# A change to a kernel

A Trainium2 kernel in Tile. Each change is traced through the code before it is run; then its result is given, and at the end why.

## The inputs

From the reference program:

~~~python
D_MODEL = 1024
BATCH = 1
SEQ = 256
DEPTH = 1
MEM_TOKENS = 256
EPS = 1e-6
MLA_HEADS = 8
MLA_NOPE = 64
MLA_ROPE = 32
MLA_V = 64
MLA_Q_RANK = 256
MLA_KV_RANK = 128
ROPE_BASE = 10000.0
Q_BLOCK = 128
HY_WIDTH = D_MODEL - MLA_HEADS * MLA_V
HY_ORDER = 2
HY_DIRS = 2
HY_BANDS = 16
HY_EMB = 1 + 2 * HY_BANDS
HY_FFN = 64
HY_TARGET = 1e-2
HY_FAST_PCT = 0.3
HY_SLOW_PCT = 1.5
OFF_Q = 0
OFF_KV = OFF_Q + MLA_Q_RANK
OFF_KR = OFF_KV + MLA_KV_RANK
OFF_HY = OFF_KR + MLA_ROPE
IN_COLS = OFF_HY + 3 * HY_WIDTH
MEM_HEADS = 4
MEM_HEAD_DIM = D_MODEL // MEM_HEADS
N_GROUPS = 4
EXPERTS_PER_GROUP = 8
TOP_K_IN_GROUP = 2
D_EXPERT = 256
D_MIX = D_MODEL
D_LRU = D_MIX // 2
D_ATTN = D_MIX - D_LRU
N_LRU_BLOCKS = 8
LRU_BLOCK = D_LRU // N_LRU_BLOCKS
CONV_WIDTH = 4
LRU_C = 8.0
N_HEADS = 8
HEAD_DIM = D_ATTN // N_HEADS
MOBA_BLOCK = 256
MOBA_TOPK = 3
Q_CHUNK = 32
REL_BUCKETS = 32
REL_MAX_DIST = 128
N_EXPERTS = N_GROUPS * EXPERTS_PER_GROUP
EXPERT_TOPK = 2
MOE_ROWS = 128
N_MOD = 6
def setup_inputs(seed=0):
    out = dict(first_inputs(seed))
    for name, value in second_inputs(seed + 1).items():
        if name != "x":
            out[name + "_2"] = value
    return out
def setup_inputs(seed=0):
    import zlib
    import numpy as np
    out = dict(_drawn_inputs(seed))
    spreads = {}
    factors = {'q_norm_g': 2.975,
     'hy_freq': 5.737,
     'attn_out_g': 3.166,
     'hy_out_g': 2.954,
     'cross_norm_g': 8.0,
     'mem_norm_g': 5.685,
     'ffn_norm_g': 3.702,
     'b_route_group': 7.656,
     'b_route_expert': 4.25,
     'final_norm_g': 20.798,
     'b_ada_2': 3.617,
     'conv_b_2': 8.0,
     'w_gate_a_2': 3.259,
     'b_gate_a_2': 64.0,
     'b_gate_x_2': 23.312,
     'rel_bias_2': 2.814,
     'norm_lru_g_2': 94.589,
     'norm_attn_g_2': 79.118,
     'ln1_b_2': 2.69,
     'b_router_group_2': 38.42,
     'b_router_expert_2': 60.756,
     'ln2_b_2': 2.76}
    for name, (base, spread) in spreads.items():
        noise = np.random.default_rng([zlib.crc32(name.encode()), seed]).standard_normal(out[name].shape)
        drawn = base * np.exp(spread * noise) if base else spread * noise
        out[name] = __import__('jax').numpy.asarray(drawn.astype(out[name].dtype))
    for name, factor in factors.items():
        out[name] = (out[name] * factor).astype(out[name].dtype)
    return out
~~~

## The kernel

This version passes the check below. Parts that the changes do not touch are left out, as marked.

~~~python
import math
from contextlib import ExitStack
import numpy as np
import concourse.bass as bass
import concourse.tile as tile
from concourse import mybir
F32 = mybir.dt.float32
F32R = mybir.dt.float32r
BF16 = mybir.dt.bfloat16
I32 = mybir.dt.int32
AF = mybir.ActivationFunctionType
ALU = mybir.AluOpType
AX = mybir.AxisListType
PSUM = bass.MemoryType.PSUM
P = 128
S = 256
D = 1024
TT = S // P
KD = D // P
EPS = 1e-6
MODS = (0, 1, 2, 3, 4, 5)
GATES = (2, 5)
LN_EPS = 1e-5
HY = 512
NE = 32
ALPHA = 2.0 ** 0.25
PC = {}
def _pc_layout():
    off = 0
    def add(name, n):
        nonlocal off
        PC[name] = (off, n)
        off += n
    add("mixg", 8)
    add("memg", 8)
    add("crossg", 8)
    add("ffng", 8)
    add("ffngp", 8)
    add("qg", 2)
    add("kvg", 1)
    add("convw0", 12)
    add("convw1", 12)
    add("convw2", 12)
    add("convb", 12)
    add("skip", 8)
    add("attng", 4)
    add("hyg", 4)
    add("hb1", 1)
    add("hf0", 1)
    add("hb2", 1)
    add("hf1", 1)
    add("negt", 2)
    add("c", 8)
    add("cw2", 16)
    add("cb2", 4)
    add("ba2", 4)
    add("bx2", 4)
    add("lam2", 4)
    add("nlru2", 4)
    add("nattn2", 4)
    for j in (0, 1, 3, 4):
        add(f"mod{j}", 8)
    for j in (3, 4):
        add(f"mod{j}p", 8)
    return off
NPC = _pc_layout()
CS = {"ident": (0, 128), "ones": (128, 128), "tri": (256, 128), "iota": (384, 128), "iota8": (512, 8), "onec": (520, 8),
      "iota1": (528, 128), "trii": (656, 32), "anti": (688, 128)}
NCS = 816
def _col(v):
    return np.ascontiguousarray(np.asarray(v).reshape(-1, P).T)
def _consts():
# ... lines 73 to 94 left out
    t = np.arange(S, dtype=np.float64)
    th = 2 * np.pi * np.mod(np.outer(t, 2 * np.arange(P) + 1), 1024) / 1024
    ff = np.concatenate([np.cos(th), -np.sin(th)], 1)
    ffp = np.ascontiguousarray(ff.reshape(P, 2, 2, P)).astype(f32)
# ... lines 99 to 116 left out
def _chunks_cols(w, width):
    k, c = w.shape[0] // P, w.shape[1]
    return np.ascontiguousarray(w.reshape(k, P, c // width, width).transpose(2, 1, 0, 3)).reshape(c // width, P, k * width)
def _chunks_rows(w, ks):
    k, c = w.shape[0] // P, w.shape[1]
    return np.ascontiguousarray(w.reshape(k // ks, ks, P, c).transpose(0, 2, 1, 3)).reshape(k // ks, P, ks * c)
def prep(inp):
# ... lines 124 to 131 left out
    def put(name, cols):
        o, n = PC[name]
        assert cols.shape[1] == n, name
        pc[: cols.shape[0], o : o + n] = cols
# ... lines 136 to 154 left out
    for j in (0, 1, 3, 4):
        put(f"mod{j}", _col(g["b_ada_2"][0].reshape(6, D)[j]))
    for j in (3, 4):
        put(f"mod{j}p", g["b_ada_2"][0].reshape(6, D)[j].reshape(P, 8))
    put("cw2", _col(g["conv_w_2"][0]))
    put("cb2", _col(g["conv_b_2"][0]))
# ... lines 161 to 190 left out
    def router(wg, we):
        r = np.concatenate([wg, we], 1)
        return np.ascontiguousarray(r.reshape(KD, P, 36).transpose(1, 0, 2))
# ... lines 194 to 204 left out
    a["wada"] = g["w_ada_2"][0].reshape(4, 2, P, 6, D).transpose(3, 0, 2, 1, 4).reshape(6, 4, P, 2048)
    a["bada"] = g["b_ada_2"].reshape(6, 4, 256)
    w2 = g["w_in_2"][0]
    a["win2"] = _chunks_cols(w2[:, :2048], 256)
    a["wv2"] = _chunks_rows(w2[:, 2048:], 4)
    def blockdiag(m):
        o = np.zeros((P, 4, P), np.float32)
        for n in range(8):
            r = (n % 2) * 64
            o[r : r + 64, n // 2, r : r + 64] = m[n]
        return o
# ... lines 216 to 222 left out
class Kern:
    def __init__(self, tc, d, ctx):
        self.tc, self.nc, self.d = tc, tc.nc, d
        self.cst = ctx.enter_context(tc.tile_pool(name="cst", bufs=1))
        self.sm = ctx.enter_context(tc.tile_pool(name="sm", bufs=2))
        self.psp = ctx.enter_context(tc.tile_pool(name="psp", bufs=1, space=PSUM))
        self.rings, self.turn, self.nsplit = [], 0, 0
    def open_ring(self, ctx, name, bufs, side="left"):
        pool = ctx.enter_context(self.tc.tile_pool(name=name, bufs=bufs, side=side, reuse_waits="tile"))
        ring = {"pool": pool, "used": [-1] * bufs, "next": 0, "name": name}
        self.rings.append(ring)
        ctx.callback(self.rings.remove, ring)
    def ps(self, name="ps"):
        return self.psp.tile([P, 512], F32, tag="ps", name=name, bufs=5)
    def pq(self, name):
        return self.psp.tile([P, 512], F32, tag="pq", name=name, bufs=3)
    def big(self, i, name, dt=F32):
        return self.cst.tile([P, 2048], dt, tag=f"b{i}", name=name)
    def tokens(self, b):
        return b.rearrange("p (t d) -> p t d", t=TT)
    def w(self, src, name="w", among=None, but=()):
        ring = min((r for r in self.rings if r["name"] in (among or r["name"]) and r["name"] not in but), key=lambda r: r["used"][r["next"]])
        ring["used"][ring["next"]] = self.turn
        ring["next"] = (ring["next"] + 1) % len(ring["used"])
        self.turn += 1
        t = ring["pool"].tile([P, 2048], F32, tag="w", name=name)
        n = src.shape[1]
        self.nc.sync.dma_start(t[:, :n], src)
        return t
    def c(self, name):
        o, n = CS[name]
        return self.cs[:, o : o + n]
    def p(self, name, i=0, n=1):
        o, _ = PC[name]
        return self.pc[:, o + i : o + i + n]
    def mm(self, out, lhsT, rhs, start, stop):
        return self.nc.tensor.matmul(out, lhsT, rhs, start=start, stop=stop)
    def mm3(self, out, lhsT, rhs, start, stop):
        (lh, ll), (rh, rl) = lhsT, rhs
        self.mm(out, lh, rh, start, False)
        self.mm(out, lh, rl, False, False)
        self.mm(out, ll, rh, False, stop)
    def tr(self, out, in_):
        n = in_.shape[0]
        return self.nc.tensor.transpose(out, in_, self.c("ident")[:n, :n])
    def rsqrt(self, src, mul, add, n, name):
        V = self.nc.vector
        v = self.sm.tile([P, n], F32, tag=f"rv{n}", name=name + "v")
        V.tensor_scalar(v, src, float(mul), float(add), ALU.mult, ALU.add)
        ih = self.sm.tile([P, n], I32, tag=f"ri{n}", name=name + "i")
        V.tensor_scalar(ih, v.bitcast(I32), 1, None, ALU.logical_shift_right)
        yi = self.sm.tile([P, n], I32, tag=f"ry{n}", name=name + "y", bufs=6)
        V.tensor_scalar(yi, ih, -1.0, 1597463007.0, ALU.mult, ALU.add)
        y = yi.bitcast(F32)
        a = self.sm.tile([P, n], F32, tag=f"ra{n}", name=name + "a")
        for _ in range(3):
            V.tensor_tensor(a, y, y, ALU.mult)
            V.scalar_tensor_tensor(a, a, -0.5, v, ALU.mult, ALU.mult)
            V.scalar_tensor_tensor(y, a, 1.5, y, ALU.add, ALU.mult)
        return y
    def bcast(self, ps_out, col):
        for t in range(TT):
            dg = self.sm.tile([P, P], F32, tag="diag", name="dg", bufs=2)
            self.nc.vector.tensor_scalar(dg, self.c("ident"), col[:, t : t + 1], None, ALU.mult)
            self.mm(ps_out[:, t * P : (t + 1) * P], self.c("ones"), dg, True, True)
    def sumsq(self, src, name):
        o = self.sm.tile([P, TT], F32, tag="ssq", name=name, bufs=4)
        for t in range(TT):
            j = self.sm.tile([P, D], BF16, tag="junk", name="junk", bufs=1)
            self.nc.scalar.activation(j, src[:, t, :], AF.Square, accum_out=o[:, t : t + 1])
        return o
    def colsum(self, out, sq):
        for t in range(TT):
            self.mm(out[:, t : t + 1], sq[:, t * P : (t + 1) * P], self.c("onec")[:, 0:1], True, True)
    def split(self, wt, half, pool):
        src = wt[:, half * 1024 : (half + 1) * 1024]
        hi, lo = (pool.tile([P, 1024], F32R, tag="w" + n, name="w" + n, bufs=3) for n in ("hi", "lo"))
        self.nc.scalar.copy(hi, src)
        self.nsplit += 1
        eng = self.nc.gpsimd if self.nsplit % 3 == 0 else self.nc.vector
        eng.tensor_tensor(lo, src, hi.bitcast(F32), ALU.subtract)
        return hi, lo
    def split_act(self, ps, hi, lo, scale, bias=None):
        A, V = self.nc.scalar, self.nc.vector
        if bias is None:
            A.activation(hi, ps, AF.Copy, scale=scale)
            V.scalar_tensor_tensor(lo, ps, scale, hi.bitcast(F32), ALU.mult, ALU.subtract)
        else:
            t = self.sm.tile([P, S], F32, tag="spl", name="spl", bufs=2)
            A.activation(t, ps, AF.Identity, scale=scale, bias=bias)
            V.tensor_copy(hi, t)
            V.tensor_tensor(lo, t, hi.bitcast(F32), ALU.subtract)
    def gemm_t(self, wt, src, pool):
        ph = self.ps()
        for half in range(2):
            hi, lo = (z.rearrange("p (k c) -> p k c", k=4) for z in self.split(wt, half, pool))
            for kk in range(4):
                k = 4 * half + kk
                for j in range(2):
                    cols = slice(j * P, (j + 1) * P)
                    self.mm3(ph[:, j * S : (j + 1) * S], (hi[:, kk, cols], lo[:, kk, cols]), (src[0][:, k, :], src[1][:, k, :]), k == 0 and j == 0, k == KD - 1 and j == 1)
        return ph
    def gemm_tok(self, srcT, wsrc, ks, pool, k0=0):
        pm = [[self.ps(f"pm{t}{n}") for n in range(2)] for t in range(TT)]
        for c, sw in enumerate(wsrc):
            wt = self.w(sw)
            for kk in range(2):
                hi, lo = self.split(wt, kk, pool)
                k = 2 * c + kk
                for t in range(TT):
                    toks = slice(t * P, (t + 1) * P)
                    for n in range(2):
                        cols = slice(n * 512, (n + 1) * 512)
                        self.mm3(pm[t][n], (srcT[0][:, k0 + k, toks], srcT[1][:, k0 + k, toks]), (hi[:, cols], lo[:, cols]), k == 0, k == ks - 1)
        return pm
    def softmax_rows(self, ps, out, scale=None):
        nc = self.nc
        pv = ps.rearrange("p (t k) -> p t k", t=TT)
        nm = self.sm.tile([P, TT], F32, tag="nm", name="nm", bufs=4)
# ... lines 342 to 344 left out
        sm = self.sm.tile([P, TT], F32, tag="smx", name="smx", bufs=4)
# ... lines 346 to 351 left out
    def probs_t(self, p, pt):
        ps = self.pq("pst")
        for kt in range(TT):
            for qt in range(TT):
                self.tr(ps[:, kt * S + qt * P : kt * S + (qt + 1) * P], p[:, qt, kt * P : (kt + 1) * P])
        self.nc.scalar.copy(pt.rearrange("p a b -> p (a b)"), ps)
    def halves(self, b):
        return b.rearrange("p (k t) -> p k t", k=KD)
    def phase_a(self, c1, c2, after_first_part):
        nc, d, tc = self.nc, self.d, self.tc
        V, A, G = nc.vector, nc.scalar, nc.gpsimd
        pl = c1.enter_context(tc.tile_pool(name="pa1", bufs=1))
        pr = c2.enter_context(tc.tile_pool(name="pa", bufs=1, side="right"))
        def L(shape, name, dt=F32, tag=None, bufs=1):
            return pl.tile(shape, dt, tag=tag or name, name=name, bufs=bufs)
        def R(shape, name, dt=F32, tag=None, bufs=1):
            return pr.tile(shape, dt, tag=tag or name, name=name, bufs=bufs)
        def big(i, name, dt=F32):
            return pr.tile([P, 2048], dt, tag=f"q{i}", name=name)
        zc = L([33, 384], "zc", tag="vv")
        zt, hw1, hw2 = zc[:, 0:256], zc[:, 256:320], L([64, 64], "hw2")
        xt = big(4, "xt")
        nc.sync.dma_start(xt, d["xt"].rearrange("p k t -> p (k t)"))
        for t, n in ((zt, "zt"), (hw1, "hw1"), (hw2, "hw2")):
            nc.scalar.dma_start(t, d[n])
        xt = self.halves(xt)
        xl, xh = (self.halves(self.big(i, n, F32R)) for i, n in ((1, "xl"), (2, "xh")))
        win = [self.w(d["win"][0])]
        nc.sync.dma_start(self.cs, d["cs"])
        win += [self.w(d["win"][1]), self.w(d["win"][2])]
        dec, hw3 = big(0, "dec"), big(2, "hw3")[:65, :]
        nc.sync.dma_start(hw3, d["hw3"])
        nc.sync.dma_start(dec, d["decay"].to_broadcast([P, 2048]))
        ff, gg = L([P, 2, 2, P], "ff"), L([P, 2, 2, P], "gg")
        rope = L([P, 3 * S], "rope")
        nc.sync.dma_start(ff, d["ff"])
        win.append(self.w(d["win"][3]))
        nc.sync.dma_start(rope, d["rope"])
        self.scratch = lambda name: L([P, 512], name, tag="od")
        self.ada, self.ada_tiles, self.ada_next = self.conditioning(), [], 0
        filler = self.filler
# ... lines 393 to 441 left out
        self.colsum(ps[:, 0:TT], sxk)
        rx = self.rsqrt(ps[:, 0:TT], 1.0 / D, EPS, TT, "rx")
        phs.append(self.gemm_t(win[1], xs, pr))
        rxb = L([P, S], "rxb")
# ... lines 446 to 450 left out
        hyena_in(1, 10, phs[1])
        nc.sync.dma_start(gg, d["gg"])
        nc.sync.dma_start(self.x, d["x"].rearrange("(t p) d -> p t d", p=P))
        self.router_weights()
        self.bias_rows(pl)
# ... lines 456 to 506 left out
        rx2 = self.sm.tile([P, TT], F32, name="rx2")
        V.tensor_tensor(rx2, rx, rx, ALU.mult)
        vq = self.sm.tile([P, 4], F32, name="vq")
        V.scalar_tensor_tensor(vq[:, 0:2], pcol[:, 0:2], 0.5, rx2, ALU.mult, ALU.mult)
        V.tensor_tensor(vq[:, 2:4], pcol[:, 2:4], rx2, ALU.mult)
        rqk = self.rsqrt(vq, 1.0 / P, EPS, 4, "rqk")
        rq = self.sm.tile([P, TT], F32, name="rq")
        V.scalar_tensor_tensor(rq, rqk[:, 0:2], 96.0 ** -0.5, rx, ALU.mult, ALU.mult)
        rkv = self.sm.tile([P, TT], F32, name="rkv")
# ... lines 516 to 518 left out
        def squares(src_ps, key, first):
            q = L([P, S], "sqt", bufs=2)
            if first:
                accs[key] = L([P, S], "sqa" + key, tag="tkr" if key == "h" else "rxb")
                A.activation(accs[key], src_ps, AF.Square)
            else:
                A.activation(q, src_ps, AF.Square)
                G.tensor_tensor(accs[key], accs[key], q, ALU.add)
# ... lines 527 to 604 left out
        mraw, sqm = mm_[:, 0], mm_[:, 1]
        nc.sync.dma_start(mraw, d["memt"].rearrange("p k t -> p (k t)"))
        memt = self.halves(mraw)
        def scores(h):
            ph = self.pq("psc")
            for t in range(TT):
                self.mm(ph[:, t * S : (t + 1) * S], qt[:, h, t * P : (t + 1) * P], kt[:, h, :], True, True)
            e = R([P, TT, S], "e", bufs=3)
            self.softmax_rows(ph, e)
            return e
        def flip(e):
            pt = R([P, TT * S], "pt", bufs=3).rearrange("p (a b) -> p a b", a=TT)
            self.probs_t(e, pt)
            return pt
        def values(h, pts):
            po = self.pq("po")
            for k in range(TT):
                for j in range(2):
                    self.mm(po[64 * j : 64 * j + 64, :S], vv[:, k, (h + j) * 64 : (h + j + 1) * 64], pts[j][:, k, :], k == 0, k == 1)
            squares(po[:, :S], "a", h == 0)
            self.split_act(po[:, :S], mixh[:, h // 2, :], mixl[:, h // 2, :], self.p("attng", h // 2))
        def memory():
            A.activation(sqm, mraw, AF.Square)
            V.tensor_reduce(sms, sqm.rearrange("p (k t) -> p t k", k=KD), AX.X, ALU.add)
            for k in range(KD):
                g = self.p("memg", k)
                A.activation(mh[:, k, :], memt[:, k, :], AF.Copy, scale=g)
                V.scalar_tensor_tensor(ml[:, k, :], memt[:, k, :], g, mh[:, k, :].bitcast(F32), ALU.mult, ALU.subtract)
# ... lines 633 to 645 left out
        self.colsum(pcol[:, 0:2], sms)
        rm = self.rsqrt(pcol[:, 0:2], 1.0 / D, EPS, TT, "rm")
        pb = self.ps()
        self.bcast(pb, rm)
# ... lines 650 to 653 left out
        self.colsum(pcol[:, 2:4], accs["a"])
        rha = self.rsqrt(pcol[:, 0:4], 1.0 / HY, EPS, 4, "rha")
        def project(half, r):
            pm = self.gemm_tok((mixh, mixl), [d["wout"][2 * half + c] for c in range(2)], 4, pr, 4 * half)
            for t in range(TT):
                for n in range(2):
                    xs_ = self.x[:, t, n * 512 : (n + 1) * 512]
                    V.scalar_tensor_tensor(xs_, pm[t][n], r[:, t : t + 1], xs_, ALU.mult, ALU.add)
        mk = self.halves(big(2, "mk"))
        def mem_keys(c):
            ph = self.gemm_t(self.w(d["wmk"][c]), (mh, ml), pr)
            V.tensor_tensor(mk[:, 2 * c : 2 * c + 2, :], ph.rearrange("p (j t) -> p j t", j=2),
                            rmb.rearrange("p (j t) -> p j t", j=1).broadcast_to([P, 2, S]), ALU.mult)
# ... lines 667 to 673 left out
        mem_keys(3)
        rc = self.rsqrt(self.sumsq(self.x, "sx1"), 1.0 / D, EPS, TT, "rc")
        rc16 = self.sm.tile([P, TT], F32, name="rc16")
        V.tensor_scalar(rc16, rc, 1.0 / 16.0, None, ALU.mult)
        self.transposed(self.x, lambda k: (xh[:, k, :], xl[:, k, :]), lambda k: (self.p("crossg", k), None))
        mv = big(0, "mv").rearrange("p (t d) -> p t d", t=TT)
        pm = self.gemm_tok((mh, ml), [d["wmv"][c] for c in range(4)], KD, pr)
        for t in range(TT):
            for n in range(2):
                A.activation(mv[:, t, n * 512 : (n + 1) * 512], pm[t][n], AF.Copy, scale=rm[:, t : t + 1])
        mq = self.halves(big(1, "mq"))
        oh_ = self.halves(big(3, "oh", F32R))
        ol_ = self.halves(big(4, "ol", F32R))
        def queries(c):
            ph = self.gemm_t(self.w(d["wmq"][c]), (xh, xl), pr)
            A.copy(mq[:, 2 * c : 2 * c + 2, :].rearrange("p j t -> p (j t)"), ph)
        def cross_scores(h):
            ph = self.pq("psc")
            for t in range(TT):
                for k in range(2):
                    self.mm(ph[:, t * S : (t + 1) * S], mq[:, 2 * h + k, t * P : (t + 1) * P], mk[:, 2 * h + k, :], k == 0, k == 1)
            e = R([P, TT, S], "e", bufs=3)
            self.softmax_rows(ph, e, rc16)
            return e
        def cross_values(h, pt):
            po = self.pq("po")
            for j in range(2):
                for k in range(TT):
                    self.mm(po[:, j * S : (j + 1) * S], mv[:, k, h * 256 + j * P : h * 256 + (j + 1) * P], pt[:, k, :], k == 0, k == 1)
            hi, lo = (z[:, 2 * h : 2 * h + 2, :].rearrange("p j t -> p (j t)") for z in (oh_, ol_))
            A.copy(hi, po)
            V.tensor_tensor(lo, po, hi.bitcast(F32), ALU.subtract)
        queries(0)
        queries(1)
        e = cross_scores(0)
        pm = None
        for h in range(4):
            if h + 2 < 4:
                queries(h + 2)
            pt = flip(e)
            if h < 3:
                e = cross_scores(h + 1)
            cross_values(h, pt)
        pm = self.gemm_tok((oh_, ol_), [d["wmo"][c] for c in range(4)], KD, pr)
        for t in range(TT):
            for n in range(2):
                xs_ = self.x[:, t, n * 512 : (n + 1) * 512]
                V.tensor_tensor(xs_, pm[t][n], xs_, ALU.add)
    def transposed(self, src, dst, affine, plain=None):
        A = self.nc.scalar
        for kk in range(4):
            ph = self.ps()
            for j in range(2):
                for t in range(TT):
                    k = 2 * kk + j
                    self.tr(ph[:, j * S + t * P : j * S + (t + 1) * P], src[:, t, k * P : (k + 1) * P])
            for j in range(2):
                k = 2 * kk + j
                g, b = affine(k)
                pj = ph[:, j * S : (j + 1) * S]
                if plain is None:
                    hi, lo = dst(k)
                    self.split_act(pj, hi, lo, g, b)
                elif b is None:
                    A.activation(plain(k), pj, AF.Copy, scale=g)
                else:
                    A.activation(plain(k), pj, AF.Identity, scale=g, bias=b)
    def conditioning(self):
        nc, d = self.nc, self.d
        G = nc.gpsimd
        sc = self.cst.tile([P, KD], F32, name="sc")
        nc.scalar.activation(sc, self.p("c", 0, 8), AF.Silu)
        self.modd = self.tc.dram_tile([6, D], F32, name="modd")
        cz = self.cst.tile([P, KD, 32], F32, name="cz")
        G.memset(cz, 0.0)
        G.tensor_copy(cz[:, :, 0], sc)
        yield
        for j in MODS:
            pm = self.ps("pada")
            if j in GATES:
                bada = self.scratch("bada")
                nc.gpsimd.dma_start(bada[:4, :256], d["bada"][j])
            for k in range(KD):
                if k % 2 == 0:
                    wt = self.ada_tiles.pop(0)
                for q in range(4):
                    rows = slice(32 * q, 32 * q + 32)
                    if j in GATES and k == 0:
                        self.mm(pm[rows, :256], self.c("ident")[:4, q : q + 32], bada[:4, :256], True, False)
                    c0 = (k % 2) * D + q * 256
                    self.mm(pm[rows, :256], cz[:, k, :], wt[:, c0 : c0 + 256], j not in GATES and k == 0, k == KD - 1)
                if k in (1, 3, 5):
                    yield
            part = self.scratch("part")
            nc.scalar.copy(part[:, :256], pm[:, :256])
            nc.gpsimd.dma_start(self.modd[j : j + 1].rearrange("o (q n) -> (o q) n", q=4), part.rearrange("(q r) n -> q r n", r=32)[:, 0, :256])
            yield
    def ada_load(self, n):
        for _ in range(n):
            j, c = divmod(self.ada_next, 4)
            self.ada_next += 1
            self.ada_tiles.append(self.w(self.d["wada"][MODS[j], c]))
    def ada_run(self, n):
        for _ in range(n):
            next(self.ada)
    def filler(self, n):
        for _ in range(n):
            self.ada_load(1)
            self.ada_run(1)
    def mod(self, j):
        return self.modd[j : j + 1, :]
    def mod_cols(self, t, j, natural):
        src = self.mod(j)
        if natural:
            self.nc.sync.dma_start(t, src.rearrange("o (p k) -> (o p) k", k=KD))
        else:
            with self.nc.allow_non_contiguous_dma(reason="a thousand words"):
                self.nc.sync.dma_start(t, src.rearrange("o (k p) -> (o p) k", p=P))
        self.nc.vector.tensor_tensor(t, t, self.p(f"mod{j}p" if natural else f"mod{j}", 0, KD), ALU.add)
    def bias_rows(self, pool):
        nc, d = self.nc, self.d
        rel = pool.tile([33, 8], F32, name="rel")
        ohb = pool.tile([33, 384], F32, tag="od", name="ohb")
        nc.gpsimd.memset(rel[32:33, :], -1.0e30)
        nc.scalar.dma_start(rel[0:32, :], d["relb"])
        nc.scalar.dma_start(ohb, d["oh"])
        ph = self.ps()
        self.mm(ph[:8, :384], rel, ohb, True, True)
        bd = pool.tile([8, 384], F32, tag="sq", name="bd")
        nc.vector.tensor_copy(bd, ph[:8, :384])
        self.bdd = self.tc.dram_tile([8, 384], F32, name="bdd")
        nc.scalar.dma_start(self.bdd, bd)
    def before_b(self, pool):
        nc, d = self.nc, self.d
        V, A = nc.vector, nc.scalar
        def T(shape, name):
            return pool.tile(shape, F32, name=name)
        self.bda, self.bdx = T([P, 4, P], "bda"), T([P, 4, P], "bdx")
        nc.sync.dma_start(self.bda, d["bda"])
        nc.sync.dma_start(self.bdx, d["bdx"])
        self.fg = T([P, D], "fg")
        nc.sync.dma_start(self.fg, d["fg"].to_broadcast([P, D]))
        self.sh1, self.sc1 = T([P, KD], "sh1"), T([P, KD], "sc1")
        self.mod_cols(self.sh1, 0, False)
        self.mod_cols(self.sc1, 1, False)
        V.tensor_scalar(self.sc1, self.sc1, 1.0, None, ALU.add)
        base = self.bdd[0:8, 0:384]
        flip = self.big(1, "flip").rearrange("p (b h k) -> p b h k", b=2, h=8)
        for b, off in ((0, 0), (1, P)):
            nc.gpsimd.dma_start(flip[:, b], bass.AP(base.tensor, base.offset + off, [[1, P], [384, 8], [1, P]]))
        yield
        self.bt = T([P, 8, 2, P], "bt")
# ... lines 826 to 839 left out
        V.tensor_scalar(pl, s2, 1.0 / 19, 1.0 / 17, ALU.mult, ALU.add)
        for j in range(15, 0, -2):
            V.tensor_tensor(pl, pl, s2, ALU.mult)
            V.tensor_scalar(pl, pl, 1.0 / j, None, ALU.add)
        V.tensor_tensor(pl, pl, s_, ALU.mult)
        V.tensor_scalar(ab, ab, 0.0, None, ALU.max)
        V.scalar_tensor_tensor(pl, pl, 2.0, ab, ALU.mult, ALU.add)
        self.sn8 = T([P, 4], "sn8")
        V.tensor_scalar(self.sn8, pl, -8.0, None, ALU.mult)
    def stats(self, src, name):
        V = self.nc.vector
        mv = self.sm.tile([P, TT, 2], F32, tag="mv", name=name, bufs=2)
        for t in range(TT):
            st = self.sm.tile([P, 2, 6], F32, tag="bst", name="bst", bufs=2)
            for i in range(2):
                V.bn_stats(st[:, i, :], src[:, t, i * 512 : (i + 1) * 512])
            V.bn_aggr(mv[:, t, :], st)
        return mv
    def norm_affine(self, x, g, b):
        V = self.nc.vector
        mv = self.stats(x, "mva")
        for t in range(TT):
            V.scalar_tensor_tensor(x[:, t, :], x[:, t, :], mv[:, t, 0:1], g, ALU.subtract, ALU.mult)
        r = self.rsqrt(mv[:, :, 1], 1.0, LN_EPS, TT, "ln")
        for t in range(TT):
            V.scalar_tensor_tensor(x[:, t, :], x[:, t, :], r[:, t : t + 1], b, ALU.mult, ALU.add)
    def phase_b(self, poolx, pool):
        nc, d = self.nc, self.d
        V, A, G = nc.vector, nc.scalar, nc.gpsimd
        x, n = self.x, self.tokens(self.big(2, "nb"))
        bt, sn8 = self.bt, self.sn8
        def T(shape, name, dt=F32, tag=None, bufs=1):
            return pool.tile(shape, dt, tag=tag or name, name=name, bufs=bufs)
        def X(shape, name, dt=F32, tag=None, bufs=1):
            return poolx.tile(shape, dt, tag=tag or name, name=name, bufs=bufs)
        self.scratch = lambda name: T([P, 512], name, tag="thy", bufs=2)
        self.ada_load(4)
        sb = self.sm.tile([P, TT, 2], F32, name="sb")
        st = self.sm.tile([P, TT, 2, 6], F32, name="stb")
        for i in range(2):
            for t in range(TT):
                cols = slice(i * 512, (i + 1) * 512)
                (G if t else V).tensor_tensor(n[:, t, cols], x[:, t, cols], self.fg[:, cols], ALU.mult)
                j = self.sm.tile([P, 512], BF16, tag="junk", name="junk", bufs=1)
                A.activation(j, x[:, t, cols], AF.Square, accum_out=sb[:, t, i : i + 1])
                V.bn_stats(st[:, t, i, :], n[:, t, cols])
        ss = self.sm.tile([P, TT], F32, name="ss")
        V.tensor_tensor(ss, sb[:, :, 0], sb[:, :, 1], ALU.add)
        r = self.rsqrt(ss, 1.0 / D, EPS, TT, "rb")
        mv = self.sm.tile([P, TT, 2], F32, tag="mv", name="mvb", bufs=2)
        for t in range(TT):
            V.bn_aggr(mv[:, t, :], st[:, t])
        va = self.sm.tile([P, TT], F32, name="va")
        V.tensor_tensor(va, mv[:, :, 1], r, ALU.mult)
        V.tensor_tensor(va, va, r, ALU.mult)
        f = self.rsqrt(va, 1.0, LN_EPS, TT, "rb2")
        V.tensor_tensor(f, f, r, ALU.mult)
        ra = self.sm.tile([P, TT], F32, name="ra")
        V.tensor_scalar(ra, r, ALPHA, None, ALU.mult)
        for t in range(TT):
            A.activation(x[:, t, :], n[:, t, :], AF.Copy, scale=ra[:, t : t + 1])
            V.tensor_scalar(n[:, t, :], n[:, t, :], mv[:, t, 0:1], f[:, t : t + 1], ALU.subtract, ALU.mult)
        uh, ul = self.halves(self.big(1, "uh", F32R)), T([P, KD, S], "ul", F32R)
        self.ada_run(4)
        self.transposed(n, lambda k: (uh[:, k, :], ul[:, k, :]), lambda k: (self.sc1[:, k : k + 1], self.sh1[:, k : k + 1]))
        def gemm_t(c):
            return self.gemm_t(self.w(d["win2"][c]), (uh, ul), pool)
        xc = T([P, 4, S], "xc")
        for c in range(2):
            ph = gemm_t(c)
            up = T([P, 2, 259], "bup", bufs=2)
            G.memset(up[:, :, 0:3], 0.0)
            A.copy(up[:, :, 3:259], ph.rearrange("p (j t) -> p j t", j=2))
            for j in range(2):
                i = 2 * c + j
                A.activation(xc[:, i, :], up[:, j, 3:259], AF.Identity, scale=self.p("cw2", 12 + i), bias=self.p("cb2", i))
                for q in range(3):
                    V.scalar_tensor_tensor(xc[:, i, :], up[:, j, q : q + 256], self.p("cw2", 4 * q + i), xc[:, i, :], ALU.mult, ALU.add)
        rg, ig = T([P, 4, S], "rg"), T([P, 4, S], "ig")
        for i in range(4):
            ph = self.ps()
            self.mm(ph[:, :S], self.bda[:, i, :], xc[:, i, :], True, True)
            self.mm(ph[:, S:], self.bdx[:, i, :], xc[:, i, :], True, True)
            A.activation(rg[:, i, :], ph[:, :S], AF.Sigmoid, bias=self.p("ba2", i))
            A.activation(ig[:, i, :], ph[:, S:], AF.Sigmoid, bias=self.p("bx2", i))
        av, th = T([P, 4, S], "av"), T([P, 4, S], "th")
        V.tensor_tensor(rg, rg, sn8.rearrange("p (i o) -> p i o", o=1).broadcast_to([P, 4, S]), ALU.mult)
        A.activation(th, rg, AF.Tanh, scale=-1.0)
        A.activation(av, rg, AF.Exp)
        G.tensor_tensor(rg, av, av, ALU.mult)
        V.scalar_tensor_tensor(th, rg, 1.0, th, ALU.add, ALU.mult)
        V.tensor_scalar(th, th, 2.0e-34, None, ALU.max)
        A.activation(th, th, AF.Sqrt)
        G.tensor_tensor(ig, ig, xc, ALU.mult)
        V.tensor_tensor(ig, ig, th, ALU.mult)
        hs = T([P, 4, S], "hs", tag="xc")
        for i in range(4):
            V.tensor_tensor_scan(hs[:, i, :], av[:, i, :], ig[:, i, :], 0.0, ALU.mult, ALU.add)
        qk = X([P, 2, 4, S], "qk")
        for m in range(2):
            for c in range(2):
                ph = gemm_t(4 + 2 * m + c)
                V.tensor_copy(qk[:, m, 2 * c : 2 * c + 2, :].rearrange("p j t -> p (j t)"), ph)
# ... lines 943 to 958 left out
        def squares(src, key, first_):
            if first_:
                accs[key] = X([P, S], "bsq" + key)
                A.activation(accs[key], src, AF.Square)
            else:
                q = X([P, S], "bsqt", bufs=2)
                A.activation(q, src, AF.Square)
                G.tensor_tensor(accs[key], accs[key], q, ALU.add)
        def scores(h):
            i, j = divmod(h, 2)
            rows = slice(64 * j, 64 * j + 64)
            qh, kh = qk[rows, 0, i, :], qk[rows, 1, i, :]
            ph = self.pq("psc")
            self.mm(ph[:, 0 : 2 * P], qh[:, P:], kh, True, True)
            self.mm(ph[:, 2 * P : 3 * P], qh[:, 0:P], kh[:, 0:P], True, True)
            e = T([P, 3 * P], "be", bufs=2)
            V.scalar_tensor_tensor(e[:, : 2 * P], ph[:, : 2 * P], 0.125, bt[:, h].rearrange("p b k -> p (b k)"), ALU.mult, ALU.add)
            V.scalar_tensor_tensor(e[:, 2 * P :], ph[:, 2 * P : 3 * P], 0.125, bt[:, h, 1, :], ALU.mult, ALU.add)
            nm = self.sm.tile([P, TT], F32, tag="nm", name="nm", bufs=4)
            sm = self.sm.tile([P, TT], F32, tag="smx", name="smx", bufs=4)
            parts = ((0, slice(2 * P, 3 * P)), (1, slice(0, 2 * P)))
            for t, cols in parts:
                V.tensor_reduce(nm[:, t : t + 1], e[:, cols], AX.X, ALU.max, negate=True)
                A.activation(e[:, cols], e[:, cols], AF.Exp, bias=nm[:, t : t + 1], accum_out=sm[:, t : t + 1])
            V.reciprocal(sm, sm)
            for t, cols in parts:
                V.tensor_scalar(e[:, cols], e[:, cols], sm[:, t : t + 1], None, ALU.mult)
            return e
        def flip(e):
            pst = self.pq("bpt")
            for b, s_ in enumerate((2, 0, 1)):
                self.tr(pst[:, b * P : (b + 1) * P], e[:, s_ * P : (s_ + 1) * P])
            pt = T([P, 3 * P], "bpts", bufs=3)
            A.copy(pt, pst[:, : 3 * P])
            return pt
        def values(i, pts):
            po = self.pq("bpo")
            for j in range(2):
                h = 2 * i + j
                o = po[64 * j : 64 * j + 64, :]
                self.mm(o[:, 0:S], vv[:, 0, h * 64 : h * 64 + 64], pts[j][:, 0 : 2 * P], True, False)
                self.mm(o[:, P:S], vv[:, 1, h * 64 : h * 64 + 64], pts[j][:, 2 * P : 3 * P], False, True)
            squares(po[:, :S], "a", i == 0)
            self.split_act(po[:, :S], mgh[:, 4 + i, :], mgl[:, 4 + i, :], self.p("nattn2", i))
        def project(half, r):
            pm = self.gemm_tok((mgh, mgl), [d["wout2"][2 * half + c] for c in range(2)], 4, pool, 4 * half)
            for t in range(TT):
                for q in range(2):
                    cols = slice(q * 512, (q + 1) * 512)
                    y = T([P, 512], "thy", bufs=2)
                    V.scalar_tensor_tensor(y, pm[t][q], r[:, t : t + 1], g1[:, cols], ALU.mult, ALU.mult)
                    G.tensor_tensor(x[:, t, cols], x[:, t, cols], y, ALU.add)
        for c in range(2):
            ph = gemm_t(2 + c)
            A.activation(gy[:, 2 * c : 2 * c + 2, :].rearrange("p j t -> p (j t)"), ph, AF.Gelu_apprx_tanh)
        g1 = T([P, D], "g1")
        nc.sync.dma_start(g1, self.mod(2).to_broadcast([P, D]))
        e, pts = scores(0), []
        for h in range(8):
            nxt = scores(h + 1) if h < 7 else None
            self.filler(1)
            pts.append(flip(e))
            e = nxt
            if h % 2:
                values(h // 2, pts[h - 1 :])
            if h == 2:
                V.tensor_tensor(hs, hs, gy, ALU.mult)
                for i in range(4):
                    squares(hs[:, i, :], "l", i == 0)
                    self.split_act(hs[:, i, :], mgh[:, i, :], mgl[:, i, :], self.p("nlru2", i))
                pcol = self.ps("bcol")
                self.colsum(pcol[:, 0:2], accs["l"])
                rl = self.rsqrt(pcol[:, 0:2], 1.0 / 512, LN_EPS, 2, "rl")
        project(0, rl)
        self.router2()
        pcol = self.ps("bcol")
        self.colsum(pcol[:, 0:2], accs["a"])
        ra = self.rsqrt(pcol[:, 0:2], 1.0 / 512, LN_EPS, 2, "rr")
        project(1, ra)
        self.filler(4)
        ln1g, ln1b = T([P, D], "ln1g", tag="ig"), T([P, D], "ln1b", tag="av")
        nc.sync.dma_start(ln1g, d["ln1g"].to_broadcast([P, D]))
        nc.sync.dma_start(ln1b, d["ln1b"].to_broadcast([P, D]))
        self.norm_affine(x, ln1g, ln1b)
        mv = self.stats(x, "mvn")
        r = self.rsqrt(mv[:, :, 1], 1.0, LN_EPS, TT, "ln2")
        self.n = self.tokens(self.big(2, "nm"))
        for t in range(TT):
            V.tensor_scalar(self.n[:, t, :], x[:, t, :], mv[:, t, 0:1], r[:, t : t + 1], ALU.subtract, ALU.mult)
    def last(self, out):
        nc, x = self.nc, self.x
        V = nc.vector
        for i in range(2):
            for t in range(TT):
                cols = slice(i * 512, (i + 1) * 512)
                (nc.gpsimd if t else V).tensor_tensor(self.acc[:, t, cols], self.acc[:, t, cols], self.g2[:, cols], ALU.mult)
                V.scalar_tensor_tensor(x[:, t, cols], x[:, t, cols], ALPHA, self.acc[:, t, cols], ALU.mult, ALU.add)
        self.norm_affine(x, self.ln2g, self.ln2b)
        o = out.rearrange("(t p) d -> p t d", p=P)
        for t in range(TT):
            nc.sync.dma_start(o[:, t], x[:, t])
    def moe(self, n, r, acc, wr, br, weights, gp, bp, spare, apart, during):
        nc, d = self.nc, self.d
        V, A, G = nc.vector, nc.scalar, nc.gpsimd
        fresh = acc is None
        with ExitStack() as ctx:
            pool = ctx.enter_context(self.tc.tile_pool(name="moe", bufs=1, side="right", reuse_waits="tile"))
            def T(shape, name, dt=F32, tag=None, bufs=1):
                return pool.tile(shape, dt, tag=tag or name, name=name, bufs=bufs)
            def bc(ap, shape):
                return ap.broadcast_to(shape)
            def load(pair):
                return [[self.w(d[m][2 * pair + e], but=apart if pair == NE // 2 - 1 else ()) for e in range(2)] for m in weights]
            ahead = [load(0), load(1)]
            work = during()
            nt = self.halves(self.big(1, "nt"))
            for kk in range(4):
                ph = self.ps()
                for j in range(2):
                    for t in range(TT):
# ... lines 1079 to 1094 left out
            def s4(name, *shape):
                return T([P, TT, *shape], name)
            def first(diff, io, name):
                sh = [P, TT, diff.shape[2]]
                cand = s4(name + "c", sh[2])
                V.scalar_tensor_tensor(cand, diff, 0.0, bc(io.rearrange("p (o e) -> p o e", o=1), sh), ALU.is_equal, ALU.mult)
                mn = s4(name + "m", 1)
                V.tensor_reduce(mn, cand, AX.X, ALU.min)
                oh = s4(name + "o", sh[2])
                V.tensor_tensor(oh, cand, bc(mn, sh), ALU.is_equal)
                return oh
# ... lines 1106 to 1134 left out
            def spread(src, name):
                o = T([P, TT, NE], name)
                for t in range(TT):
                    V.tensor_tensor(o[:, t].rearrange("p (g e) -> p g e", g=4),
                                    bc(go[:, t, :].rearrange("p (g o) -> p g o", o=1), [P, 4, 8]),
                                    bc(src[:, t, :].rearrange("p (o e) -> p o e", o=1), [P, 4, 8]), ALU.mult)
                return o
# ... lines 1142 to 1144 left out
            self.mm(pr[:, 0:32], tri, me[:, 0], True, True)
            self.mm(pr[:, 32:64], ones, me[:, 0], True, False)
            self.mm(pr[:, 32:64], tri, me[:, 1], False, True)
            for t in range(TT):
                self.mm(pr[:32, 64:65], me[:, t], self.c("onec")[:, 0:1], t == 0, t == 1)
# ... lines 1150 to 1174 left out
            def gather(oh, xe, width):
                per = 512 // width
                for kk in range(0, KD, per):
# ... lines 1178 to 1185 left out
                    for k in range(kk, kk + per):
                        g, pk = gp[:, k : k + 1], pg_[:, (k - kk) * width : (k - kk + 1) * width]
                        if k % 2 and bp is None:
                            A.activation(xe[:, k, :], pk, AF.Copy, scale=g)
                        elif k % 2:
# ... lines 1191 to 1193 left out
                        else:
                            V.tensor_scalar(xe[:, k, :], pk, g, bp[:, k : k + 1], ALU.mult, ALU.add)
            def back(ohw, rows, tag=""):
                pst = self.pq("pst")
                for t in range(TT):
                    self.tr(pst[:rows, t * P : (t + 1) * P], ohw[:, t, :])
                s = T([P, S], "s" + tag, F32R, bufs=1 if tag else 2)
                V.tensor_scalar(s[:rows], pst[:rows, :S], 0.0, None, ALU.is_gt)
                ws = T([P, 1], "ws", bufs=3)
                V.tensor_reduce(ws[:rows], pst[:rows, :S], AX.X, ALU.add)
                return s, ws
            def hidden(xe, gu, ws, rows, tag=""):
                pgu = self.ps("pgu")
                for part, ws_ in enumerate(gu):
# ... lines 1208 to 1211 left out
                sl = T([P, 256], "sl")
                A.activation(sl[:rows], pgu[:rows, 0:256], AF.Silu)
                hw = T([P, 2, P], "hw" + tag, bufs=1 if tag else 2)
                V.scalar_tensor_tensor(hw[:rows], pgu[:rows, 256:512].rearrange("p (q j) -> p j q", j=2), ws[:rows],
                                       sl[:rows].rearrange("p (q j) -> p j q", j=2), ALU.mult, ALU.mult)
                return hw
            first_add = [fresh, fresh]
            def scatter(hw, down, s, rows):
                pt = self.pq("pht")
                for j in range(2):
                    self.tr(pt[:, j * P : j * P + rows], hw[:rows, j, :])
                ht = T([P, 2, P], "ht", bufs=2)
                A.copy(ht[:, :, :rows], pt[:, :256].rearrange("p (j s) -> p j s", j=2)[:, :, :rows])
                pys = []
                for half in range(2):
                    py = self.ps("py")
# ... lines 1228 to 1232 left out
                for half, py in enumerate(pys):
                    cols = slice(half * 512, half * 512 + 512)
                    yh = T([P, 512], "yh", F32R, bufs=3)
                    yl = T([P, 512], "yl", F32R, bufs=2)
                    A.copy(yh[:rows], py[:rows])
                    V.tensor_tensor(yl[:rows], py[:rows], yh[:rows].bitcast(F32), ALU.subtract)
                    for t in range(TT):
                        pa = self.pq("pacc")
                        self.mm(pa, s[:rows, t * P : (t + 1) * P], yh[:rows], True, False)
                        self.mm(pa, s[:rows, t * P : (t + 1) * P], yl[:rows], False, True)
                        if first_add[half]:
                            V.tensor_copy(acc[:, t, cols], pa)
                        else:
                            V.tensor_tensor(acc[:, t, cols], pa, acc[:, t, cols], ALU.add)
                    first_add[half] = False
            i4 = bc(iota1[:, 0:64].rearrange("p (o s) -> p o s", o=1), [P, 4, 64])
            def prepare(quad):
                oh = T([P, TT, S], "oh", F32R, bufs=2)
                ohw = T([P, TT, S], "ohw", bufs=2)
                for t in range(TT):
                    e4 = rank[:, t, 4 * quad : 4 * quad + 4].rearrange("p (e o) -> p e o", o=1)
                    w4 = we[:, t, 4 * quad : 4 * quad + 4].rearrange("p (e o) -> p e o", o=1)
                    V.tensor_tensor(oh[:, t].rearrange("p (e s) -> p e s", e=4), i4, bc(e4, [P, 4, 64]), ALU.is_equal)
                    G.tensor_tensor(ohw[:, t].rearrange("p (e s) -> p e s", e=4), oh[:, t].bitcast(F32).rearrange("p (e s) -> p e s", e=4), bc(w4, [P, 4, 64]), ALU.mult)
                xe = T([P, KD, S], "xe") if quad % 2 == 0 else xodd
                gather(oh, xe, S)
                return xe, ohw
            def static_pair(xe, ohw, wts, j):
                s, ws = back(ohw[:, :, j * P : (j + 1) * P], P)
                return hidden(xe[:, :, j * P : (j + 1) * P], wts[:2], ws, P), wts[2], s, P
            def overflow(v, among, tag=""):
                oh = T([P, TT, 64], "oh", F32R, bufs=2)
                ohw = T([P, TT, 64], "ohv")
                for t in range(TT):
# ... lines 1267 to 1270 left out
                    V.tensor_scalar(oh[:, t], ohw[:, t], 0.0, None, ALU.is_gt)
                ev = nc.sync.value_load(ovi[0:1, v : v + 1], min_val=0, max_val=31)
                wts = [[self.w(d[m][bass.ds(ev, 1)].rearrange("o p n -> (o p) n"), among=among)] for m in weights]
                xe = T([P, KD, 64], "xe")
# ... lines 1275 to 1313 left out
            for pair in range(NE // 2):
# ... lines 1315 to 1318 left out
                cur = static_pair(xe, ohw, wts, j)
                if j == 0 and quad + 1 < NE // 4:
                    nxt = prepare(quad + 1)
                if todo is not None:
# ... lines 1323 to 1341 left out
def build(tc, d, out, stop=None):
    nc = tc.nc
    with ExitStack() as ctx:
        K = Kern(tc, d, ctx)
        T = lambda shape, name: K.cst.tile(shape, F32, name=name)
        K.cs, K.pc = T([P, NCS], "cs"), T([P, NPC], "pc")
        K.x = T([P, TT, D], "x")
        nc.sync.dma_start(K.pc, d["pc"])
        def pool(c, name, side="left"):
            return c.enter_context(tc.tile_pool(name=name, bufs=1, side=side, reuse_waits="tile"))
        def done(name):
            if stop == name:
                nc.sync.dma_start(out.rearrange("(t p) d -> p t d", p=P), K.x)
            return stop == name
        K.open_ring(ctx, "ring1", 4)
        cb, cm = ctx.enter_context(ExitStack()), ctx.enter_context(ExitStack())
        def after_first_part():
            K.open_ring(ctx2, "ring2", 3)
            K.pers = pool(cb, "pers")
            K.open_ring(cm, "ring3", 2)
        br = [T([P, 36], f"br{i}") for i in range(2)]
        wr = [T([P, KD, 36], f"wr{i}") for i in range(2)]
        def gained(w, g):
            nc.vector.tensor_tensor(w, w, g.rearrange("p (k o) -> p k o", o=1).broadcast_to([P, KD, 36]), ALU.mult)
        def router_weights():
            for i, sfx in enumerate(("", "2")):
                nc.gpsimd.dma_start(br[i], d["br" + sfx].to_broadcast([P, 36]))
                nc.gpsimd.dma_start(wr[i], d["wr" + sfx])
            gained(wr[0], K.p("ffng", 0, 8))
        K.router_weights = router_weights
# ... lines 1372 to 1376 left out
        K.open_ring(cm, "ring4", 3, "right")
        r = K.rsqrt(K.sumsq(K.x, "sf"), 1.0 / D, EPS, TT, "rf")
        def during():
            before = K.before_b(K.pers)
            next(before)
            yield
            next(before, None)
        K.mods = [K.cst.tile([P, KD], F32, name=n) for n in ("sh2", "sc2", "sh2p", "sc2p")]
        def router2():
            for t, (j, natural) in zip(K.mods, ((3, False), (4, False), (3, True), (4, True))):
                K.mod_cols(t, j, natural)
            sh2, sc2, sh2p, sc2p = K.mods
            for t in (sc2, sc2p):
                nc.vector.tensor_scalar(t, t, 1.0, None, ALU.add)
            ph = K.ps()
            for k in range(KD):
                K.mm(ph[0:1, 0:36], sh2[:, k : k + 1], wr[1][:, k, :], k == 0, k == KD - 1)
            row = K.sm.tile([1, 36], F32, name="srow")
            nc.vector.tensor_copy(row, ph[0:1, 0:36])
            K.mm(ph[:, 64:100], K.c("ones")[0:1, :], row, True, True)
            nc.vector.tensor_tensor(br[1], ph[:, 64:100], br[1], ALU.add)
            gained(wr[1], sc2)
# ... lines 1399 to 1411 left out
        K.g2, K.ln2g, K.ln2b = (mid.tile([P, D], F32, name=n) for n in ("g2", "ln2g", "ln2b"))
        def rows():
            for t, src in ((K.g2, K.mod(5)), (K.ln2g, d["ln2g"]), (K.ln2b, d["ln2b"])):
                nc.sync.dma_start(t, src.to_broadcast([P, D]))
            yield
        K.moe(K.n, None, None, wr[1], br[1], ("w1", "w3", "w2"), sc2p, sh2p, 1, ("ring5",), rows)
        K.last(out)
def kernel(**inputs):
    import concourse.bacc as bacc
    from concourse.bass_utils import run_bass_kernel_spmd
    arrays = prep(inputs)
    nc = bacc.Bacc("TRN2", target_bir_lowering=False, num_devices=1)
    d = {n: nc.dram_tensor(n, a.shape, F32, kind="ExternalInput").ap() for n, a in arrays.items()}
    out = nc.dram_tensor("out", (S, D), F32, kind="ExternalOutput").ap()
    with tile.TileContext(nc, schedule_with_timeline_sim=True) as tc:
        build(tc, d, out)
    r = run_bass_kernel_spmd(nc, [arrays], core_ids=[0])
    return r.results[0]["out"].reshape(1, S, D)
~~~

## The check

Each version is built for the chip and then run in the instruction-level simulator with its race detector on. The run must end, and the outputs must be finite and agree with the reference within bounds. A version can fail by a data race, a semaphore race, a deadlock, NaN or inf, wrong values, a read of memory that it has not written, or a refusal by the build. The simulator fills memory that was never written with NaN and refuses most reads of bytes that still belong to an earlier tile. Tile gives a tile its slot at its first write; tiles of one tag take their slots in the order in which the code first writes them, while other ready work may be reordered; a deadlock over slots is found when the kernel is built.

## Change 1, to the kernel above

~~~diff
--- before.py
+++ after.py
@@ -18,7 +18,7 @@
 TT = S // P
 KD = D // P
 EPS = 1e-6
-MODS = (0, 1, 2, 3, 4, 5)
+MODS = (0, 1, 3, 2, 4, 5)
 GATES = (2, 5)
 LN_EPS = 1e-5
 HY = 512
@@ -750,16 +750,13 @@
         yield
         for j in MODS:
             pm = self.ps("pada")
-            if j in GATES:
-                bada = self.scratch("bada")
-                nc.gpsimd.dma_start(bada[:4, :256], d["bada"][j])
             for k in range(KD):
                 if k % 2 == 0:
                     wt = self.ada_tiles.pop(0)
                 for q in range(4):
                     rows = slice(32 * q, 32 * q + 32)
                     if j in GATES and k == 0:
-                        self.mm(pm[rows, :256], self.c("ident")[:4, q : q + 32], bada[:4, :256], True, False)
+                        self.mm(pm[rows, :256], self.c("ident")[:4, q : q + 32], self.bada[:4, :256], True, False)
                     c0 = (k % 2) * D + q * 256
                     self.mm(pm[rows, :256], cz[:, k, :], wt[:, c0 : c0 + 256], j not in GATES and k == 0, k == KD - 1)
                 if k in (1, 3, 5):
@@ -772,6 +769,9 @@
         for _ in range(n):
             j, c = divmod(self.ada_next, 4)
             self.ada_next += 1
+            if c == 0 and MODS[j] in GATES:
+                self.bada = self.scratch("bada")
+                self.nc.gpsimd.dma_start(self.bada[:4, :256], self.d["bada"][MODS[j]])
             self.ada_tiles.append(self.w(self.d["wada"][MODS[j], c]))
     def ada_run(self, n):
         for _ in range(n):
@@ -883,17 +883,16 @@
                 j = self.sm.tile([P, 512], BF16, tag="junk", name="junk", bufs=1)
                 A.activation(j, x[:, t, cols], AF.Square, accum_out=sb[:, t, i : i + 1])
                 V.bn_stats(st[:, t, i, :], n[:, t, cols])
-        ss = self.sm.tile([P, TT], F32, name="ss")
-        V.tensor_tensor(ss, sb[:, :, 0], sb[:, :, 1], ALU.add)
-        r = self.rsqrt(ss, 1.0 / D, EPS, TT, "rb")
+        v = self.sm.tile([P, 2 * TT], F32, name="vb")
+        ms, va = v[:, 0:TT], v[:, TT:]
+        V.tensor_tensor(ms, sb[:, :, 0], sb[:, :, 1], ALU.add)
+        V.tensor_scalar(ms, ms, 1.0 / D, EPS, ALU.mult, ALU.add)
         mv = self.sm.tile([P, TT, 2], F32, tag="mv", name="mvb", bufs=2)
         for t in range(TT):
             V.bn_aggr(mv[:, t, :], st[:, t])
-        va = self.sm.tile([P, TT], F32, name="va")
-        V.tensor_tensor(va, mv[:, :, 1], r, ALU.mult)
-        V.tensor_tensor(va, va, r, ALU.mult)
-        f = self.rsqrt(va, 1.0, LN_EPS, TT, "rb2")
-        V.tensor_tensor(f, f, r, ALU.mult)
+        V.scalar_tensor_tensor(va, ms, LN_EPS, mv[:, :, 1], ALU.mult, ALU.add)
+        rf = self.rsqrt(v, 1.0, 0.0, 2 * TT, "rb")
+        r, f = rf[:, 0:TT], rf[:, TT:]
         ra = self.sm.tile([P, TT], F32, name="ra")
         V.tensor_scalar(ra, r, ALPHA, None, ALU.mult)
         for t in range(TT):
~~~

### Trace

1. The diff, hunk by hunk.
   - `MODS` becomes (0, 1, 3, 2, 4, 5). This changes the order in which rows of the DRAM tile `modd` are produced and which `wada[j]` is loaded at each position.
   - In `conditioning`, the `bada` scratch tile and its gpsimd load leave the generator. The k = 0 matmul into `pm[rows, :256]` reads `self.bada` instead.
   - In `ada_load`, `self.bada` is made by `self.scratch("bada")` and loaded when c == 0 and the row is a gate (2 or 5). In phase_b this uses tag "thy" with bufs=2.
   - In `phase_b`, two [P, 2] rsqrt calls become one [P, 4] call over the new tile "vb". The tiles `ss` and the old `va` go. `r` and `f` become slices of `rf`.

2. How many steps does one position of `conditioning` take? There is one initial `yield`. For each j there are then yields after k = 1, 3 and 5, and one after the write to `self.modd[j : j + 1]`. That is four `next` calls per row, each popping one tile (`if k % 2 == 0: wt = self.ada_tiles.pop(0)`). The row at position q is therefore written only after tiles 4q to 4q+3 have been popped, that is, after 4(q+1) tiles have been loaded.

3. How many tiles can have been loaded at each point? `ada_load` computes `j, c = divmod(self.ada_next, 4)` and then `MODS[j]`, so at most 24 loads are possible before an index error.
   - phase_b prints `self.ada_load(4)`, then `self.filler(1)` once per h for eight trips, then `self.filler(4)`: 4 + 8 + 4 = 16 loads.
   - At most 24 − 16 = 8 loads can precede phase_b, whatever the left-out lines of phase_a and the first moe contain.
   - `before_b` needs rows 0 and 1, which takes those 8 loads. The two bounds agree.

4. Loads and runs use the same `MODS`, so the pairing of tile and row holds. Position 2 loads `wada[3]` and writes row 3, position 3 does row 2, position 4 does row 4 and position 5 does row 5. Weight, bias and destination agree for each.

5. Who writes each row before its first reader?
   - Rows 0 and 1 are read by `mod_cols` in `before_b` at positions 0 and 1, which are unchanged.
   - Rows 3 and 4 are read in `self.router2()` after the h loop. By then 8 + 4 + 8 = 20 tiles have been run, so positions 0 to 4 (rows 0, 1, 3, 2, 4) are written.
   - Row 5 is read in `rows()` of the second moe, after `self.filler(4)` has completed position 5.
   - Row 2 is read by `nc.sync.dma_start(g1, self.mod(2).to_broadcast([P, D]))`, which stands before `e, pts = scores(0), []` and so before the h loop.

6. Is row 2 written before the `g1` load? When that line is issued, phase_b has done `self.ada_load(4)` and `self.ada_run(4)`, and no printed filler before it.
   - At most 8 + 4 = 12 tiles have been loaded, so at most positions 0, 1 and 2 are complete.
   - Under the old order position 2 was row 2, so `g1` read a written row.
   - Under the new order position 2 is row 3. Row 2 is position 3 and needs tiles 12 to 15, which `filler(1)` loads and runs at h = 0, 1, 2 and 3. The write to `modd[2:3]` comes in the filler of h = 3.
   - Lines 943 to 958 of phase_b are left out. A load hidden there would lower the bound before phase_b by the same amount, so the total at `g1` still cannot exceed 12. The printed loads after `g1` number 8 + 4 = 12, and 24 − 12 = 12.

7. Can scheduling save it? Dependencies come from the order in which the code accesses a tile. The read of row 2 precedes its write, so the write is the later party and must wait for the read. No edge makes the read wait for a later write. The read finds 1024 floats of `modd` that nothing has written, in every schedule. Nothing else in the printed code writes `modd`, which is made once by `dram_tile`.

8. Where does the row go? `project(0, rl)` uses `g1[:, cols]` as the second multiplier of `y`, which is added into `x`. NaN fill in row 2 would spread over all of `x` if the run got that far. There is no later reload of `g1`.

9. Is `self.bada` alive when used? For row 2, the filler at h = 0 allocates it and loads it with c = 0, and the same filler's `ada_run(1)` runs k = 0 and reads it. The next "thy" tile is `part` at h = 3, in the other of two slots. For row 5, the first trip of `filler(4)` does the same after the `y` tiles of `project(1, ra)`, whose reads by GpSimd release their slots. `bada` sits in [:4, :256] of a [P, 512] tile, as before. No cycle shows.

10. Is the merged rsqrt right? `ms` = sum/D + EPS = 1/r². The old f was r · (var · r² + LN_EPS)^−1/2 = (var + LN_EPS · ms)^−1/2. The new `va` is `ms * LN_EPS + mv[:, :, 1]`, the same value. `rsqrt(v, 1.0, 0.0, 4, "rb")` then gives r in columns 0 to 1 and f in columns 2 to 3.

11. Do the slots of width 4 hold? Tag "ry4" has 6 bufs, and earlier users such as `rqk` and `rha` are in phase_a. `rf` is read through the normalisation of `n` and no longer. The operands are [P, 2] fp32 in SBUF on VectorE, starting at partition 0. The hunk is sound.

12. Weighing. The rsqrt merge and the earlier bias load close. The reordered `MODS` puts the row-2 write after the `g1` read in program order, on every schedule. The forecast is a failure at the `g1` load, a read of DRAM never written. NaN in `x` would be its next symptom, so E is the alternative label should the read itself go unreported.

Verdict before the run: it reads memory that it has not written, or goes out of bounds (chance of passing: 3 in 100).

### Result

The version produced NaN or inf.

~~~text
NonfiniteError: modd_112 has 131072 nan elements, 100%
~~~

## Trying a fix

Steps 6 and 7 found this fault. The 131072 NaN elements of `modd_112` are 128 × 1024, the broadcast read of `self.mod(2)` into `g1`. The repair must place that load after the h = 3 filler and before `project(0, rl)`, the first use of `g1`, keeping the new `MODS`.

~~~diff
--- before.py
+++ after.py
@@ -1011,6 +1011,4 @@
             ph = gemm_t(2 + c)
             A.activation(gy[:, 2 * c : 2 * c + 2, :].rearrange("p j t -> p (j t)"), ph, AF.Gelu_apprx_tanh)
-        g1 = T([P, D], "g1")
-        nc.sync.dma_start(g1, self.mod(2).to_broadcast([P, D]))
         e, pts = scores(0), []
         for h in range(8):
@@ -1029,4 +1027,6 @@
                 self.colsum(pcol[:, 0:2], accs["l"])
                 rl = self.rsqrt(pcol[:, 0:2], 1.0 / 512, LN_EPS, 2, "rl")
+        g1 = T([P, D], "g1")
+        nc.sync.dma_start(g1, self.mod(2).to_broadcast([P, D]))
         project(0, rl)
         self.router2()
~~~

After the h loop 20 tiles have been run, so rows 0, 1, 3, 2 and 4 of `modd` are written, and the `g1` load waits for the write of row 2. `g1` keeps its own tag and size, so the space total stays. `project` reads `g1` only when called. The remaining risk is a second fault in the early `bada` load or the merged rsqrt, but the order of the "thy" tiles and the algebra both hold. Chance of passing: 91 in 100.

The patched version passed the check.

The run confirms the cure in the simulator; the patched version was not run on a chip. The patch keeps the new `MODS`, the early `bada` load and the merged rsqrt. It gives up only the place of the `g1` load before the h loop. The count of 20 tiles run, given with the patch, rests on left-out lines for the runs before phase_b; the passing run bears out that row 2 is written by then. A load right after the filler of h = 3 would also follow the write. The two hunks ran only together, as one move of the load.

## Why change 1 failed

Tile orders a read of `modd` only after the writes that the code makes earlier. A write that stands later waits for the read, and never the reverse. That rule, with the fill of unwritten memory stated with the check, decides the case. Before the change, row 2 held the third position and was complete after `self.ada_run(4)`, ahead of the `g1` line.

By the code, a chip would be harmed too (not run): `g1` would hold whatever lay in that DRAM, and `project` multiplies it into `x`.

The trace in hindsight. Steps 3 and 6 decided it, with the upper bound on loads, and step 7 carried it to an unwritten read. Steps 3, 6 and 7 hold. Step 12 and the verdict found the right read but put the wrong class of failure first: the run reported NaN, at the read of `modd` itself and not later in `x`. Step 11 calls the operands [P, 2]; those inside the merged `rsqrt` are [P, 4], some of them int32, which does not change its conclusion. Step 5 rests partly on left-out lines for the runs before phase_b, while step 6 needs only the upper bound, which no hidden line can raise. The patched version passed with the merged rsqrt and the early `bada` load in place, so the doubts about them close in the simulator, and no second fault showed.

To carry over. When a change reorders the rows that an interleaved generator produces, count the steps run before each reader and check that the row it reads is already written in program order.
